# A change to a kernel

A Trainium2 kernel in Tile for eight cores. Each change is traced through the code before it is run; then its result is given, and at the end why.

## The inputs

From the reference program:

~~~python
D_MODEL = 2048
BATCH = 1
SEQ = 256
DEPTH = 1
D_MIX = D_MODEL
GM_GROUPS = 8
GM_DIM = 128
GM_WIDTH = GM_GROUPS * GM_DIM
CHUNK = 128
NA_HEADS = 16
HEAD_DIM = 64
NA_WIDTH = NA_HEADS * HEAD_DIM
IN_WIDTH = 2 * GM_WIDTH + 3 * NA_WIDTH
GRID_W = 64
NA_ROWS = 8
NA_COLS = 16
N_KEYS = 128
N_EXPERTS = N_KEYS * N_KEYS
PEER_HEADS = 8
PEER_QDIM = 256
PEER_QHALF = PEER_QDIM // 2
PEER_TOPK = 16
PEER_CHUNK = 128
ALPHA = (2.0 * DEPTH) ** 0.25
BETA = (8.0 * DEPTH) ** -0.25
LN_EPS = 1e-5
kernel_name = "hymba_gmlp_natten_peer_deepnorm"
_first_inputs = setup_float32
_narrow_inputs = setup_float32
~~~

The reference program's inputs, by name, type and shape, before any split over the cores:

~~~text
x: bfloat16 [1, 256, 2048]
w_in: bfloat16 [1, 2048, 5120]
b_in: bfloat16 [1, 5120]
v_norm_g: bfloat16 [1, 1024]
v_norm_b: bfloat16 [1, 1024]
w_spatial: bfloat16 [1, 8, 128, 128]
b_spatial: bfloat16 [1, 8, 128]
rpb: bfloat16 [1, 16, 15, 31]
w_out: bfloat16 [1, 2048, 2048]
b_out: bfloat16 [1, 2048]
ln1_g: bfloat16 [1, 2048]
ln1_b: bfloat16 [1, 2048]
peer_wq: bfloat16 [1, 2048, 2048]
peer_subkeys: bfloat16 [1, 8, 2, 128, 128]
peer_u: bfloat16 [1, 16384, 2048]
peer_v: bfloat16 [1, 16384, 2048]
ln2_g: bfloat16 [1, 2048]
ln2_b: bfloat16 [1, 2048]
~~~

## The kernel

This version passes the check below. Parts that the changes do not touch are left out, as marked.

~~~python
import ml_dtypes
import numpy as np
import concourse.bass as bass
from concourse import mybir
ALL = ("core_a", "core_b", "hbm")
ALPHA = 2.0 ** 0.25
EPS = 1e-5
BF = mybir.dt.bfloat16
F32 = mybir.dt.float32
I32 = mybir.dt.int32
OP = mybir.AluOpType
AF = mybir.ActivationFunctionType
GROUPS = [list(range(8))]
KB = 1024
def input_shard_spec():
    return {
        "w_spatial": (None, ALL, None, None),
        "b_spatial": (None, ALL, None),
        "v_norm_g": (None, ALL),
        "v_norm_b": (None, ALL),
        "rpb": (None, ALL, None, None),
        "w_out": (None, None, ALL),
# ... lines 23 to 27 left out
    }
def _window_mask():
    col = np.arange(64)
    start = np.clip(col - 8, 0, 48)
    kcol = np.arange(64)[None, :]
    inside = (kcol >= start[:, None]) & (kcol < start[:, None] + 16)
    m = np.where(inside, 0.0, -1e30).astype(np.float32)
    return np.concatenate([m[::-1], m[::-1]], axis=0)
def _codes():
    c = [b for b in range(16)] + [16 + b for b in range(8)]
    c += [a * 16 + b for a in (2, 3) for b in range(5)]
    c += [a * 16 + b for a in (4, 5, 6, 7) for b in range(3)]
    c += [a * 16 for a in range(8, 16)]
    return np.array(c, dtype=np.int32)
def kernel(tc, ins, outs):
    nc = tc.nc
    out = outs[0]
    V, A, G, T, S = nc.vector, nc.scalar, nc.gpsimd, nc.tensor, nc.sync
    codes = _codes()
    NC_ = len(codes)
# ... lines 48 to 61 left out
    with tc.sbuf_pool(name="sb", bufs=1) as sb, tc.psum_pool(name="ps", bufs=1) as ps:
        def at(kb, shape, dt=BF, name=None):
            return sb.tile(shape, dt, name=name, tag=name, offset=int(round(kb * KB)))
        def bank_a(shape, dt=F32, name="pa"):
            return ps.tile(shape, dt, name=name, tag="a", bufs=4)
        def bank_b(shape, dt=F32, name="pb"):
            return ps.tile(shape, dt, name=name, tag="b", bufs=4)
        def bc(ap, axis, shape):
            return ap.unsqueeze(axis).to_broadcast(shape)
        E0 = 64
# ... lines 72 to 77 left out
        ident2 = at(c0, [128, 2, 128], name="ident2")
        ident = ident2[:, 0, :]
        iota_bf = ident2[:, 1, :]
        pr = at(c0 + 0.5, [128, 3, 32], F32, name="pr")
        stg8 = at(c0 + 0.875, [128, 8, 12], F32, name="stg8")
        sm = at(c0 + 1.25, [128, 64], F32, name="sm")
# ... lines 84 to 92 left out
        skT = at(115, [128, 2, 128], F32, name="skT")
        xs = at(46, [128, 2, 256], name="xs")
        zr = at(c1 + 2.8125, [128, 8, 4, 16], name="zr")
        zT = at(56, [128, 2, 256], name="zT")
        zo = at(55, [128, 2, 256], name="zo")
        zsq = at(53, [128, 2, 256], F32, name="zsq")
        xTo = at(47, [128, 2, 256], name="xTo")
        sts = at(57, [128, 2, 2], F32, name="sts")
        stz = at(c0 + 1.5, [128, 8, 4], F32, name="stz")
        dg = at(148, [128, 2, 2, 128], F32, name="dg")
        ones32 = at(63, [128, 128], F32, name="ones32")
        brow = at(57.25, [1, 5, 128], name="brow")
        ones1 = at(58.5, [1, 256], name="ones1")
        onesf = at(59, [128, 128], name="onesf")
        rows = at(59.25, [32, 128], name="rows")
        rowv = at(62.25, [4, 128], name="rowv")
        lnV = at(62.75, [128, 4], F32, name="lnV")
        bsrow = at(59.5, [1, 128], name="bsrow")
        bor = at(59.75, [1, 256], name="bor")
        wsn = at(60.25, [128, 128], name="wsn")
        wsT = at(60.5, [128, 128], name="wsT")
        Cc = at(60.75, [128, 128], F32, name="Cc")
        bsb = at(61.25, [128, 128], F32, name="bsb")
        skn = at(61.75, [128, 2, 128], name="skn")
        qP = at(51, [128, 2, 256], name="qP")
# ... lines 118 to 121 left out
        xT = at(E0 + 28, [128, 16, 256], name="xT")
        wo = at(E0 + 36, [128, 16, 256], name="wo")
        mixg = [at(E0 + 44 + 4 * i, [128, 8, 256], name=f"mixg{i}") for i in range(2)]
        uT = at(m0, [128, 256], name="uT")
        kT = at(m0 + 1, [128, 256], name="kT")
        vg = at(m0 + 1.5, [128, 2, 128], F32, name="vg")
        vhat = at(m0 + 2.5, [128, 2, 128], name="vhat")
        vpad = at(m0 + 3, [128, 2, 2, 128], name="vpad")
        bias6 = at(m0 + 4, [128, 2, 6, 64], name="bias6")
        bm = at(m0 + 5.5, [128, 2, 6, 64], name="bm")
        PT = at(m0 + 9, [128, 2, 2, 256], name="PT")
        mixT = at(m0 + 11, [128, 2, 256], name="mixT")
        svs = at(52, [128, 256], F32, name="svs")
        pbuf4 = [at(48 + 0.5 * i, [128, 256], name=f"pbuf{i}") for i in range(4)]
        wq = at(140, [128, 16, 256], name="wq")
        gz = at(164, [128, 16, 258], name="gz")
        gzv = gz[:].rearrange("p (r j) c -> p j r c", j=2)
        W = at(172.5, [128, 16, 256], name="W")
        Gr = at(180.5, [128, 8, 16, 32], name="Gr")
        with tc.manual_schedule(engines={mybir.EngineType.PE, mybir.EngineType.SP, mybir.EngineType.DVE, mybir.EngineType.Activation, mybir.EngineType.Pool}):
            def after(inst, *froms):
                for f in froms:
                    tc.add_manual_dep(inst.ins, f.ins.name, mybir.DependencyInfo(mybir.DependencyClass.Sync, mybir.DependencyReason.DATA), reason="gate")
            S.dma_start(out=ident2[:].rearrange("p a b -> p (a b)"), in_=cb_d[:, 0:256])
            S.dma_start(out=xn[0][:], in_=ins["x"][0, 0:128, :])
            S.dma_start(out=xn[1][:], in_=ins["x"][0, 128:256, :])
            pid = S.partition_id()
            w_in = ins["w_in"][0].rearrange("(k p) (s c) -> p k s c", p=128, s=5)
            def w_load(s):
                S.dma_start(out=win[s][:], in_=w_in[:, :, s, bass.ds(pid * 128, 128)])
            w_load(2)
            b_in = ins["b_in"].rearrange("o (s c) -> o s c", s=5)
            S.dma_start(out=brow[:], in_=b_in[:, :, bass.ds(pid * 128, 128)])
            w_load(3)
            S.dma_start(out=cbt[:], in_=cb_d[:, 256:448])
            rp = ins["rpb"]
            for half, d0 in ((0, 5), (1, 4)):
                for h in range(2):
                    src = bass.AP(rp, h * 465 + d0 * 31 - 48, [[1, 64], [31, 6], [1, 64]])
                    S.dma_start(out=bias6[64 * half:64 * half + 64, h, :, :], in_=src)
            w_load(1)
            w_load(4)
            S.dma_start(out=rowv[0:1, :], in_=ins["v_norm_g"][0:1, :])
            S.dma_start(out=rowv[1:2, :], in_=ins["v_norm_b"][0:1, :])
            S.dma_start(out=rowv[2:4, :], in_=ins["ln1_g"][0, bass.ds(pid * 256, 256)].rearrange("(j c) -> j c", j=2))
            S.dma_start(out=bsrow[:], in_=ins["b_spatial"][0])
            S.dma_start(out=wsn[:], in_=ins["w_spatial"][0, 0])
            w_load(0)
            S.dma_start(out=xs[:], in_=ins["x"][0].rearrange("(a p) d -> p a d", p=128)[:, :, bass.ds(pid * 256, 256)])
            S.dma_start(out=bor[:], in_=ins["b_out"][0:1, :])
            S.dma_start(out=skn[:], in_=ins["peer_subkeys"][0, 0].rearrange("h n k -> n h k"))
            S.dma_start(out=rows[0:16, :], in_=ins["ln1_g"][0].rearrange("(k c) -> k c", k=16))
            S.dma_start(out=rows[16:32, :], in_=ins["ln1_b"][0].rearrange("(k c) -> k c", k=16))
            UT, UN, VT = [], [], {}
            ubase = (84, 88, 128, 132, 64, 68)
            def u_load(n, *gates):
                un = at(ubase[n % 6], [128, 2048], name=f"un{n}")
                UN.append(un)
                after(S.dma_start(out=un[:], in_=ins["peer_u"][0, n * 128:(n + 1) * 128, :]), *gates)
            def u_transpose(n, engines):
                ut = at(4 * n, [128, 16, 128], name=f"ut{n}")
                UT.append(ut)
                for half in range(2):
                    tp = bank_b([128, 8, 128], BF, name="tpu")
                    for kk in range(8):
                        k = 8 * half + kk
                        T.transpose(tp[:, kk, :], UN[n][:, k * 128:(k + 1) * 128], ident)
                    if engines[half] == "v":
                        V.tensor_copy(ut[:, 8 * half:8 * half + 8, :], tp[:])
                    else:
                        A.copy(ut[:, 8 * half:8 * half + 8, :], tp[:])
            def v_load(n, *gates):
                vt = at(E0 + 4 * n, [128, 2048], name=f"v{n}")
                VT[n] = vt
                after(S.dma_start(out=vt[:], in_=ins["peer_v"][0, n * 128:(n + 1) * 128, :]), *gates)
            G.memset(onesf[:], 1.0)
            G.memset(ones1[:], 1.0)
            G.memset(ones32[:], 1.0)
            V.tensor_copy(identf, ident)
            G.memset(expo[:], -0.5)
            G.memset(vpad[:], 0.0)
            G.memset(qP[:], 0.0)
            with tc.collective(
                replica_groups=GROUPS,
                shared_outs=[stg8[:], mixg[0][:], mixg[1][:], gzv[:, 0, :, 0:256], gzv[:, 1, :, 0:256], stz[:], zr[:], pr[:], Gr[:]],
                sems=9,
            ) as cc:
                warm = bank_a([128, 128], name="warm")
                for _ in range(20):
                    T.matmul(warm[:], onesf[:], onesf[:], start=True, stop=True)
                tps = [bank_b([128, 4, 256], BF, name="tp") for _ in range(4)]
                for a in range(2):
                    for k in range(16):
                        T.transpose(tps[k // 4][:, k % 4, a * 128:(a + 1) * 128], xn[a][:, k * 128:(k + 1) * 128], ident)
                for j in range(4):
                    if j % 2 == 0:
                        V.tensor_copy(xT[:, 4 * j:4 * j + 4, :], tps[j][:])
                    else:
                        A.copy(xT[:, 4 * j:4 * j + 4, :], tps[j][:])
                def proj_t(s, name):
                    p = bank_a([128, 256], name=name)
                    for k in range(16):
                        T.matmul(p[:], win[s][:, k, :], xT[:, k, :], start=(k == 0), stop=False)
                    T.matmul(p[:], brow[0:1, s, :], ones1[:], start=False, stop=True)
                    return p
                def proj_n(s, name):
                    p = bank_a([128, 2, 128], name=name)
                    for a in range(2):
                        for k in range(16):
                            T.matmul(p[:, a, :], xT[:, k, a * 128:(a + 1) * 128], win[s][:, k, :], start=(k == 0), stop=False)
                        T.matmul(p[:, a, :], ones1[0:1, 0:128], brow[0:1, s, :], start=False, stop=True)
                    return p
# ... lines 234 to 243 left out
                for i in range(4):
                    a, h = divmod(i, 2)
                    pS = bank_a([128, 256], name="pS")
                    pSs.append(pS)
                    sl = 2 if a == 0 else 0
                    T.matmul(pS[:], qP[:, h, a * 128:(a + 1) * 128], kT[:], start=True, stop=False)
                    T.matmul(pS[:], flip, bm[:, h, sl:sl + 4, :].rearrange("p i c -> p (i c)"), start=False, stop=True)
                for i in range(4):
                    V.tensor_reduce(am[:, i:i + 1], pSs[i][:], axis=mybir.AxisListType.X, op=OP.max, negate=True)
                    A.activation(pbuf4[i][:], pSs[i][:], AF.Exp, bias=am[:, i:i + 1], accum_out=am[:, 4 + i:5 + i])
                for i in range(4):
# ... lines 255 to 258 left out
                for a in range(2):
                    V.bn_stats(stv[:, a, :], vg[:, a, :])
                cc.remote_dma_broadcast_einops(stg8[:], stv[:].rearrange("p a s -> p (a s)"), remote_sem=cc.sems[0], repeat="R p f -> S p R f")
                cc.wait_inc(cc.sems[0], 16, acquire=[stg8[:]])
                for h in range(2):
                    tp = bank_b([128, 2, 256], BF, name="tpp")
                    for kt in range(2):
                        for a in range(2):
                            T.transpose(tp[:, kt, a * 128:(a + 1) * 128], pbuf4[2 * a + h][:, kt * 128:(kt + 1) * 128], ident)
                    gate = V.tensor_copy(PT[:, h], tp[:])
                tp = bank_b([128, 4], BF, name="tpr")
                T.transpose(tp[:], rowv[:], ident[0:4, 0:4])
                V.tensor_copy(lnV[:], tp[:])
                tp = bank_b([128, 128], BF, name="tpw")
                T.transpose(tp[:], wsn[:], ident)
                V.tensor_copy(wsT[:], tp[:])
                after(S.dma_start(out=wo[:], in_=ins["w_out"][0].rearrange("(k p) c -> p k c", p=128)), gate)
                pva = proj_n(4, "pva")
                for h in range(2):
                    A.copy(vpad[:, :, h, 64 * h:64 * h + 64], pva[:, :, 64 * h:64 * h + 64])
                pu = bank_a([128, 256], name="pu")
                psv = bank_b([128, 2, 128], name="psv")
                for k in range(16):
                    T.matmul(pu[:], win[0][:, k, :], xT[:, k, :], start=(k == 0), stop=False)
                    if k == 3:
                        pO = bank_a([128, 256], name="pO")
# ... lines 285 to 292 left out
                        V.tensor_copy(mixT[:, 1, :], pO[:])
                        cc.remote_dma_broadcast_einops(mixg[1][:], mixT[:, 1, :], remote_sem=cc.sems[1], repeat="R p f -> S p R f")
                        cc.wait_inc(cc.sems[1], 16, acquire=[mixg[1][:]])
                        prs = bank_b([128, 2, 128], name="prs")
                        T.matmul(prs[:, 0, :], onesf[:], wsT[:], start=True, stop=True)
                        T.matmul(prs[:, 1, :], ones1[0:1, 0:128], bsrow[:], start=True, stop=True)
                        for a in range(2):
                            V.tensor_scalar(vhat[:, a, :], vg[:, a, :], sm[:, 2 * a:2 * a + 1], sm[:, 6 + a:7 + a], op0=OP.subtract, op1=OP.mult)
                        V.tensor_copy(bsb[:], prs[:, 1, :])
                        V.scalar_tensor_tensor(Cc[:], prs[:, 0, :], lnV[:, 1:2], bsb[:], op0=OP.mult, op1=OP.add)
                    if k == 13:
                        for a in range(2):
                            T.matmul(psv[:, a, :], vhat[:, a, :], wsT[:], start=True, stop=True)
                T.matmul(pu[:], brow[0:1, 0, :], ones1[:], start=False, stop=True)
                A.activation(uT[:], pu[:], AF.Gelu)
                V.scalar_tensor_tensor(svs[:].rearrange("p (a c) -> p a c", a=2), psv[:], lnV[:, 0:1], bc(Cc[:], 1, [128, 2, 128]), op0=OP.mult, op1=OP.add)
                gate = V.tensor_tensor(mixT[:, 0, :], svs[:], uT[:], op=OP.mult)
                cc.remote_dma_broadcast_einops(mixg[0][:], mixT[:, 0, :], remote_sem=cc.sems[2], repeat="R p f -> S p R f")
                cc.wait_inc(cc.sems[2], 16, acquire=[mixg[0][:]])
                u_load(0, gate)
                u_load(1)
                tp = bank_b([128, 2, 256], BF, name="tpx")
                for j in range(2):
                    for a in range(2):
                        T.transpose(tp[:, j, a * 128:(a + 1) * 128], xs[:, a, j * 128:(j + 1) * 128], ident)
                A.copy(xTo[:], tp[:])
                tp = bank_b([128, 2, 16], BF, name="tpr")
                T.transpose(tp[:].rearrange("p s k -> p (s k)"), rows[:], ident[0:32, 0:32])
                A.copy(gz[:, :, 256:258].rearrange("p k s -> p s k"), tp[:])
                tp = bank_b([128, 2, 128], BF, name="tps")
                for f in range(2):
                    T.transpose(tp[:, f, :], skn[:, f, :], ident)
                A.copy(skT[:], tp[:])
                pzs = [bank_a([128, 256], name="pz") for _ in range(2)]
                for j in range(2):
                    T.matmul(pzs[j][:], bor[0:1, j * 128:(j + 1) * 128], ones1[:], start=True, stop=False)
                    for r in range(8):
                        T.matmul(pzs[j][:], wo[:, 8 + r, j * 128:(j + 1) * 128], mixg[1][:, r, :], start=False, stop=False)
                pst = bank_b([128, 2, 2], name="pst")
                for j in range(2):
                    for r in range(8):
                        T.matmul(pzs[j][:], wo[:, r, j * 128:(j + 1) * 128], mixg[0][:, r, :], start=False, stop=(r == 7))
                    V.scalar_tensor_tensor(zT[:, j, :], xTo[:, j, :], ALPHA, pzs[j][:], op0=OP.mult, op1=OP.add)
                    V.tensor_scalar(zo[:, j, :], zT[:, j, :], lnV[:, 2 + j:3 + j], None, op0=OP.mult)
                    A.activation(zsq[:, j, :], zT[:, j, :], AF.Square)
                    cc.remote_dma_broadcast_einops(gzv[:, j, :, 0:256], zo[:, j, :], remote_sem=cc.sems[3 + j], repeat="R p f -> S p R f")
                    cc.wait_inc(cc.sems[3 + j], 16, acquire=[gzv[:, j, :, 0:256]])
                u_transpose(0, "va")
                for a in range(2):
                    for j in range(2):
                        T.matmul(pst[:, a, 0:1], zT[:, j, a * 128:(a + 1) * 128], onesf[:, 0:1], start=(j == 0), stop=(j == 1))
                    for j in range(2):
                        T.matmul(pst[:, a, 1:2], zsq[:, j, a * 128:(a + 1) * 128], ones32[:, 0:1], start=(j == 0), stop=(j == 1))
                gate = V.tensor_scalar(sts[:], pst[:], 1.0 / 2048, None, op0=OP.mult)
                cc.remote_dma_broadcast_einops(stz[:], sts[:].rearrange("p a s -> p (a s)"), remote_sem=cc.sems[5], repeat="R p f -> S p R f")
                cc.wait_inc(cc.sems[5], 16, acquire=[stz[:]])
                after(S.dma_start(out=wq[:], in_=ins["peer_wq"][0].rearrange("(k p) c -> p k c", p=128)), gate)
                u_load(2)
                S.dma_start(out=cwt[:], in_=ci_d[:])
                for n in range(3, 8):
                    u_load(n)
                for n, m in zip(range(8, 16), (2, 3, 4, 7, 8, 9, 10, 11)):
                    u_load(n)
                    v_load(m)
                korder = [2 * r + j for j in range(2) for r in range(8)]
                S4 = sm[:, 8:12]
# ... lines 359 to 366 left out
                for a in range(2):
                    V.tensor_scalar(dg[:, 1, a, :], identf, sm[:, 16 + a:17 + a], None, op0=OP.mult)
                def spread():
                    for i, dst in enumerate((nmu, rsb)):
                        pb = bank_b([128, 256], name="pb")
                        T.matmul(pb[:], ones32[:], dg[:, i].rearrange("p a t -> p (a t)"), start=True, stop=True)
                        V.tensor_copy(dst[:], pb[:])
                gelu = []
                late = {9: 0, 10: 1, 11: 5, 12: 6, 13: 12, 14: 13, 15: 14}
                hc = [at(c1 + 3.875 + 0.03125 * i, [128, 2], F32, name=f"hc{i}") for i in range(3)]
                hs = [at(122 + i, [128, 256], F32, name=f"hs{i}") for i in range(2)]
                def hidden(n):
                    ph = bank_a([128, 258], name="ph")
                    for j, k in enumerate(korder):
                        T.matmul(ph[:], UT[n][:, k, :], gz[:, k, :], start=(j == 0), stop=(j == 15))
                    return ph
                def hidden_out(n, ph):
                    c, t = hc[n % 3], hs[n % 2]
                    V.tensor_copy(c[:], ph[:, 256:258])
                    V.scalar_tensor_tensor(t[:], nmu[:], c[:, 0:1], ph[:, 0:256], op0=OP.mult, op1=OP.add)
                    G.tensor_tensor(t[:], t[:], rsb[:], op=OP.mult)
                    gelu.append(A.activation(W[:, n, :], t[:], AF.Gelu, bias=c[:, 1:2]))
                    if n in late:
                        v_load(late[n], gelu[n])
                u_transpose(1, "aa")
                ph0 = hidden(0)
                ph1 = hidden(1)
                spread()
                hidden_out(0, ph0)
                hidden_out(1, ph1)
                cc.remote_dma_broadcast_einops(zr[:], zT[:].rearrange("p j (a t) -> p (j a) t", a=2), remote_sem=cc.sems[8], rearrange="R p q (S t) -> S p R q t")
                cc.wait_inc(cc.sems[8], 16, acquire=[zr[:]])
                t0 = 120
                qTs = at(t0, [128, 2, 256], F32, name="qTs")
                picks = at(112, [16, 3, 256], F32, name="picks")
                pqs = [bank_a([128, 258], name="pqs") for _ in range(2)]
                for f in range(2):
                    for j, k in enumerate(korder):
                        T.matmul(pqs[f][:], wq[:, k, f * 128:(f + 1) * 128], gz[:, k, :], start=(j == 0), stop=(j == 15))
                for f in range(2):
                    c = hc[2 - 2 * f]
                    V.tensor_copy(c[:], pqs[f][:, 256:258])
                    V.scalar_tensor_tensor(qTs[:, f, :], nmu[:], c[:, 0:1], pqs[f][:, 0:256], op0=OP.mult, op1=OP.add)
                    V.tensor_tensor(qTs[:, f, :], qTs[:, f, :], rsb[:], op=OP.mult)
                    V.tensor_scalar(qTs[:, f, :], qTs[:, f, :], c[:, 1:2], None, op0=OP.add)
                u_transpose(2, "va")
                u_transpose(3, "aa")
                pk3s = []
                def topk(a):
                    pss = bank_a([128, 2, 128], name="pss")
                    for f in range(2):
                        T.matmul(pss[:, f, :], qTs[:, f, a * 128:(a + 1) * 128], skT[:, f, :], start=True, stop=True)
                    b0 = 116 + 8 * a
                    ee = at(b0, [128, 2, 128], I32, name=f"ee{a}")
                    mr = at(b0 + 1, [128, 128], F32, name=f"mr{a}")
                    v16 = at(b0 + 1.5, [128, 2, 16], F32, name=f"v16{a}")
                    idx = at(b0 + 1.625, [128, 2, 16], I32, name=f"idx{a}")
                    idxf = at(b0 + 1.75, [128, 2, 16], BF, name=f"idxf{a}")
                    cand = at(b0 + 1.875, [128, 64], F32, name=f"cand{a}")
                    cnd2 = at(b0 + 2.125, [128, 64], F32, name=f"cnd2{a}")
                    c16 = at(b0 + 2.375, [128, 16], F32, name=f"c16{a}")
                    ab = at(b0 + 2.4375, [128, 2, 16], I32, name=f"ab{a}")
                    abf = at(b0 + 2.5625, [128, 2, 16], BF, name=f"abf{a}")
                    pk3 = at(b0 + 2.6875, [128, 3, 16], F32, name=f"pk3{a}")
                    ge = at(b0 + 2.875, [128, 24], F32, name=f"ge{a}")
                    eq = at(b0 + 3, [128, 2, 16, 16], BF, name=f"eq{a}")
                    V.scalar_tensor_tensor(ee[:], pss[:].bitcast(I32), -128, bc(iotai[:, 0:128], 1, [128, 2, 128]), op0=OP.bitwise_and, op1=OP.bitwise_or)
                    yield
# ... lines 435 to 481 left out
                    yield
                    pk3s.append(pk3)
                gens = [topk(a) for a in range(2)]
                for g in gens:
# ... lines 486 to 488 left out
                for n in range(2, 4):
                    phs.append(hidden(n))
                    u_transpose(2 + n, "aa")
                for i, _ in enumerate(zipped):
                    if i == 8:
                        hidden_out(2, phs[0])
                    if i == 20:
                        hidden_out(3, phs[1])
                for g in gens:
                    for _ in g:
                        pass
                ph4 = hidden(4)
                u_transpose(6, "aa")
                ph5 = hidden(5)
                for a in range(2):
                    pkp = bank_a([16, 3, 128], name="pkp")
                    for f in range(3):
                        T.transpose(pkp[:, f, :], pk3s[a][:, f, :], identf)
                    (V.tensor_copy, A.copy)[a](picks[:, :, a * 128:(a + 1) * 128], pkp[:])
                cc.remote_dma_broadcast_einops(pr[:], picks[:], remote_sem=cc.sems[6], rearrange="R k c (S t) -> S (R k) c t")
                cc.wait_inc(cc.sems[6], 16, acquire=[pr[:]])
                OH1 = at(148, [128, 32, 128], name="OH1")
                OH2 = at(156, [128, 32, 128], name="OH2")
                Gs = at(140, [128, 128, 32], name="Gs")
                def one_hots(b):
                    for t in range(4 * b, 4 * b + 4):
                        V.tensor_scalar(OH2[:, t, :], iota_bf, pr[:, 1, t:t + 1], None, op0=OP.is_equal)
                        V.tensor_scalar(OH1[:, t, :], iota_bf, pr[:, 0, t:t + 1], pr[:, 2, t:t + 1], op0=OP.is_equal, op1=OP.mult)
                def gates(b):
                    pg = bank_a([128, 4, 128], name="pg")
                    for i in range(4):
                        T.matmul(pg[:, i, :], OH2[:, 4 * b + i, :], OH1[:, 4 * b + i, :], start=True, stop=True)
                    A.copy(Gs[:, :, 4 * b:4 * b + 4].rearrange("p n t -> p t n"), pg[:])
                batches = {5: (0,), 6: (1, 2), 7: (3,), 8: (4, 5), 9: (6,), 10: (7,)}
                hidden_out(4, ph4)
                for n in range(5, 12):
                    hidden_out(n, ph5 if n == 5 else hidden(n))
                    u_transpose(2 + n, "aa")
                    for b in batches.get(n - 1, ()):
                        gates(b)
                    for b in batches.get(n, ()):
                        one_hots(b)
                cc.remote_dma_broadcast_einops(Gr[:], Gs[:], remote_sem=cc.sems[7], rearrange="R p (S n) t -> S p R n t")
                cc.wait_inc(cc.sems[7], 16, acquire=[Gr[:]])
                def weigh(*ns):
                    for n in ns:
                        w3 = W[:, n, :].rearrange("p (r t) -> p r t", r=8)
                        V.tensor_tensor(w3, w3, Gr[:, :, n, :], op=OP.mult)
                vorder = (2, 3, 4, 7, 8, 9, 10, 11, 0, 1, 5, 6, 12, 13, 14, 15)
                for n in range(12, 16):
                    hidden_out(n, hidden(n))
                    if n == 13:
                        weigh(*vorder[:4])
                    if n == 14:
                        weigh(*vorder[4:8])
                    if n < 14:
                        u_transpose(2 + n, "aa")
                weigh(*vorder[8:])
                v_load(15)
            ys = {(0, 0): at(0, [128, 8, 256], name="ys0"),
                  (1, 0): at(4, [128, 8, 192], name="ys10"),
                  (1, 1): at(7, [128, 8, 64], name="ys11")}
            parts = {0: ((0, 4),), 1: ((0, 3), (3, 4))}
            yr = {(0, 0): at(8, [128, 8, 256], name="yr0"),
                  (1, 0): at(12, [128, 8, 192], name="yr10"),
                  (1, 1): at(15, [128, 8, 64], name="yr11")}
# ... lines 555 to 567 left out
            zr2 = at(36, [128, 4, 128], name="zr2")
            zn = at(35, [128, 2, 256], name="zn")
            for i, nm in enumerate(("ln1_g", "ln1_b", "ln2_g", "ln2_b")):
                S.dma_start(out=lnr[:, i, :], in_=bass.AP(ins[nm], 0, [[0, 16], [256, 8], [1, 256]]))
            with tc.collective(
                replica_groups=GROUPS, shared_outs=[t_[:] for t_ in list(yr.values()) + og + og1], sems=6
            ) as cc:
                def expand(a, part, bank, mid={}):
                    s0, s1 = parts[a][part]
                    py = [bank([128, 512], name="py") for _ in range(s0, s1)]
# ... lines 578 to 592 left out
                    cc.remote_dma_broadcast_einops(dst[:], mine[:].rearrange("p c f -> p (c f)"), remote_sem=sem, rearrange="R (S a) (c f) -> S (a c) R f", sizes=dict(c=8))
                    cc.wait_inc(sem, 16, acquire=[dst[:]])
                def reduce(a, part):
                    s0, s1 = parts[a][part]
                    sl = slice(64 * s0, 64 * s1)
                    src = yr[a, part][:]
                    psum = bank_a([128, 64 * (s1 - s0)], name="psum")
                    for r in range(8):
                        T.matmul(psum[:], ident, src[:, r, :], start=(r == 0), stop=(r == 7))
                    tot = psum[:]
                    V.scalar_tensor_tensor(z2[a][:, sl], res[:, a, sl], ALPHA, tot, op0=OP.mult, op1=OP.add, accum_out=st[a][:, part, 0:1])
                    V.scalar_tensor_tensor(sq[:, sl], z2[a][:, sl], 1.0, z2[a][:, sl], op0=OP.mult, op1=OP.mult, accum_out=st[a][:, part, 1:2])
                    if part == 0:
                        V.tensor_scalar(st[a][:, 0, 1:2], st[a][:, 0, 1:2], 256.0 * EPS, None, op0=OP.add)
                def finish(a):
                    pm = bank_a([128, 2], name="pm")
                    np_ = len(parts[a])
# ... lines 610 to 618 left out
                    if a == 0:
                        cc.remote_dma_broadcast_einops(og[0][:], on[0][:], remote_sem=cc.sems[3], repeat="R (a c) f -> S (R a) (c f)", sizes=dict(c=8))
                        cc.wait_inc(cc.sems[3], 16, acquire=[og[0][:]])
                        S.dma_start(out=out[0, 0:128, :], in_=og[0][:])
                    else:
                        rows = out[0, 128:256, :].rearrange("(r h a) f -> h r a f", r=8, h=2)
                        for h in range(2):
                            cc.remote_dma_broadcast_einops(og1[h][:], on[1][64 * h:64 * h + 64, :], remote_sem=cc.sems[4 + h], repeat="R (a c) f -> S (R a) (c f)", sizes=dict(c=8))
                        for h in range(2):
                            cc.wait_inc(cc.sems[4 + h], 16, acquire=[og1[h][:]])
                            (S, A)[h].dma_start(out=rows[h], in_=og1[h][:])
                st6 = at(33.5, [128, 2, 6], F32, name="st6")
                def residual_in():
                    tp = bank_b([128, 2, 2, 128], BF, name="tpn")
                    for a in range(2):
                        for j in range(2):
                            T.transpose(tp[:, a, j, :], zr2[:, 2 * j + a, :], ident)
                    A.copy(zn[:], tp[:].rearrange("p a j c -> p a (j c)"))
                    for a in range(2):
                        s_ = sm[:, 32 + 8 * a:40 + 8 * a]
                        V.bn_stats(st6[:, a, :], zn[:, a, :])
                        V.bn_aggr(s_[:, 0:2], st6[:, a, :])
                        V.scalar_tensor_tensor(s_[:, 1:2], s_[:, 0:1], s_[:, 0:1], s_[:, 1:2], op0=OP.mult, op1=OP.add)
                def residual_out():
                    pm = bank_b([128, 2, 2], name="pm1")
                    for a in range(2):
                        s_ = sm[:, 32 + 8 * a:40 + 8 * a]
                        T.matmul(pm[:, a, :], blk, s_[:, 0:2], start=True, stop=True)
                    for a in range(2):
                        s_ = sm[:, 32 + 8 * a:40 + 8 * a]
# ... lines 649 to 652 left out
                    for a in range(2):
                        s_ = sm[:, 32 + 8 * a:40 + 8 * a]
                        V.tensor_scalar(res[:, a, :], zn[:, a, :], s_[:, 0:1], s_[:, 4:5], op0=OP.subtract, op1=OP.mult)
                        V.tensor_tensor(res[:, a, :], res[:, a, :], lnr[:, 0, :], op=OP.mult)
                        V.tensor_tensor(res[:, a, :], res[:, a, :], lnr[:, 1, :], op=OP.add)
                for q in range(4):
                    V.tensor_copy(zr2[:, q, :].rearrange("p (t r) -> p t r", r=8), zr[:, :, q, :].rearrange("p r t -> p t r"))
                expand(0, 0, bank_a, {3: residual_in, 7: residual_out})
                expand(1, 0, bank_b, {5: lambda: reduce(0, 0), 8: lambda: finish(0)})
                expand(1, 1, bank_b)
                reduce(1, 0)
                reduce(1, 1)
                finish(1)
~~~

## The check

Each version is built for the chip and then run in the instruction-level simulator with its race detector on. The run must end, and the outputs must be finite and agree with the reference within bounds. A version can fail by a data race, a semaphore race, a deadlock, NaN or inf, wrong values, a read of memory that it has not written, or a refusal by the build. The simulator fills memory that was never written with NaN and refuses most reads of bytes that still belong to an earlier tile. Tile gives a tile its slot at its first write; tiles of one tag take their slots in the order in which the code first writes them, while other ready work may be reordered; a deadlock over slots is found when the kernel is built.

## Change 1, to the kernel above

~~~diff
--- before.py
+++ after.py
@@ -104,8 +104,9 @@
         brow = at(57.25, [1, 5, 128], name="brow")
         ones1 = at(58.5, [1, 256], name="ones1")
         onesf = at(59, [128, 128], name="onesf")
-        rows = at(59.25, [32, 128], name="rows")
-        rowv = at(62.25, [4, 128], name="rowv")
+        rows = at(59.25, [128, 2, 16], name="rows")
+        rowg = at(58, [1, 256], name="rowg")
+        rowv = at(62.25, [2, 128], name="rowv")
         lnV = at(62.75, [128, 4], F32, name="lnV")
         bsrow = at(59.5, [1, 128], name="bsrow")
         bor = at(59.75, [1, 256], name="bor")
@@ -135,7 +136,7 @@
         pbuf4 = [at(48 + 0.5 * i, [128, 256], name=f"pbuf{i}") for i in range(4)]
         wq = at(140, [128, 16, 256], name="wq")
         gz = at(164, [128, 16, 258], name="gz")
-        gzv = gz[:].rearrange("p (r j) c -> p j r c", j=2)
+        gzv = gz[:].rearrange("p (k j) c -> p j k c", j=2)
         W = at(172.5, [128, 16, 256], name="W")
         Gr = at(180.5, [128, 8, 16, 32], name="Gr")
         with tc.manual_schedule(engines={mybir.EngineType.PE, mybir.EngineType.SP, mybir.EngineType.DVE, mybir.EngineType.Activation, mybir.EngineType.Pool}):
@@ -163,29 +164,42 @@
             w_load(4)
             S.dma_start(out=rowv[0:1, :], in_=ins["v_norm_g"][0:1, :])
             S.dma_start(out=rowv[1:2, :], in_=ins["v_norm_b"][0:1, :])
-            S.dma_start(out=rowv[2:4, :], in_=ins["ln1_g"][0, bass.ds(pid * 256, 256)].rearrange("(j c) -> j c", j=2))
+            S.dma_start(out=rowg[:], in_=ins["ln1_g"][0:1, bass.ds(pid * 256, 256)])
             S.dma_start(out=bsrow[:], in_=ins["b_spatial"][0])
             S.dma_start(out=wsn[:], in_=ins["w_spatial"][0, 0])
             w_load(0)
             S.dma_start(out=xs[:], in_=ins["x"][0].rearrange("(a p) d -> p a d", p=128)[:, :, bass.ds(pid * 256, 256)])
             S.dma_start(out=bor[:], in_=ins["b_out"][0:1, :])
             S.dma_start(out=skn[:], in_=ins["peer_subkeys"][0, 0].rearrange("h n k -> n h k"))
-            S.dma_start(out=rows[0:16, :], in_=ins["ln1_g"][0].rearrange("(k c) -> k c", k=16))
-            S.dma_start(out=rows[16:32, :], in_=ins["ln1_b"][0].rearrange("(k c) -> k c", k=16))
-            UT, UN, VT = [], [], {}
+            S.dma_start(out=rows[:, 0, :], in_=ins["ln1_g"][0].rearrange("(p k) -> p k", k=16))
+            S.dma_start(out=rows[:, 1, :], in_=ins["ln1_b"][0].rearrange("(p k) -> p k", k=16))
+            UT, UN, VT = {}, [], {}
             ubase = (84, 88, 128, 132, 64, 68)
+            blockwise = (2, 7, 8, 12, 13, 14, 15)
             def u_load(n, *gates):
-                un = at(ubase[n % 6], [128, 2048], name=f"un{n}")
+                src = ins["peer_u"][0, n * 128:(n + 1) * 128, :]
+                if n in blockwise:
+                    un = at(ubase[n % 6], [128, 4, 512], name=f"un{n}")
+                    for i in range(4):
+                        after(S.dma_start(out=un[32 * i:32 * i + 32, :, :], in_=src[:, 512 * i:512 * i + 512].rearrange("(g b) c -> b g c", b=32)), *gates)
+                else:
+                    un = at(ubase[n % 6], [128, 2048], name=f"un{n}")
+                    after(S.dma_start(out=un[:], in_=src), *gates)
                 UN.append(un)
-                after(S.dma_start(out=un[:], in_=ins["peer_u"][0, n * 128:(n + 1) * 128, :]), *gates)
+            def u_blocks(n):
+                ut = at(4 * n, [128, 16, 128], name=f"ut{n}")
+                UT[n] = ut
+                for g in range(4):
+                    V.transpose(ut[:, :, 32 * g:32 * g + 32], UN[n][:, g, :].rearrange("p (a k) -> p k a", k=16))
             def u_transpose(n, engines):
+                if n in blockwise:
+                    return u_blocks(n)
                 ut = at(4 * n, [128, 16, 128], name=f"ut{n}")
-                UT.append(ut)
+                UT[n] = ut
                 for half in range(2):
                     tp = bank_b([128, 8, 128], BF, name="tpu")
                     for kk in range(8):
-                        k = 8 * half + kk
-                        T.transpose(tp[:, kk, :], UN[n][:, k * 128:(k + 1) * 128], ident)
+                        T.transpose(tp[:, kk, :], UN[n][:, 8 * half + kk::16], ident)
                     if engines[half] == "v":
                         V.tensor_copy(ut[:, 8 * half:8 * half + 8, :], tp[:])
                     else:
@@ -267,7 +281,9 @@
                             T.transpose(tp[:, kt, a * 128:(a + 1) * 128], pbuf4[2 * a + h][:, kt * 128:(kt + 1) * 128], ident)
                     gate = V.tensor_copy(PT[:, h], tp[:])
                 tp = bank_b([128, 4], BF, name="tpr")
-                T.transpose(tp[:], rowv[:], ident[0:4, 0:4])
+                T.transpose(tp[:, 0:2], rowv[:], ident[0:2, 0:2])
+                for j in range(2):
+                    T.transpose(tp[:, 2 + j:3 + j], rowg[0:1, j::2], ident[0:1, 0:1])
                 V.tensor_copy(lnV[:], tp[:])
                 tp = bank_b([128, 128], BF, name="tpw")
                 T.transpose(tp[:], wsn[:], ident)
@@ -314,28 +330,26 @@
                 tp = bank_b([128, 2, 256], BF, name="tpx")
                 for j in range(2):
                     for a in range(2):
-                        T.transpose(tp[:, j, a * 128:(a + 1) * 128], xs[:, a, j * 128:(j + 1) * 128], ident)
+                        T.transpose(tp[:, j, a * 128:(a + 1) * 128], xs[:, a, j::2], ident)
                 A.copy(xTo[:], tp[:])
-                tp = bank_b([128, 2, 16], BF, name="tpr")
-                T.transpose(tp[:].rearrange("p s k -> p (s k)"), rows[:], ident[0:32, 0:32])
-                A.copy(gz[:, :, 256:258].rearrange("p k s -> p s k"), tp[:])
+                A.copy(gz[:, :, 256:258].rearrange("p k s -> p s k"), rows[:])
                 tp = bank_b([128, 2, 128], BF, name="tps")
                 for f in range(2):
                     T.transpose(tp[:, f, :], skn[:, f, :], ident)
                 A.copy(skT[:], tp[:])
                 pzs = [bank_a([128, 256], name="pz") for _ in range(2)]
                 for j in range(2):
-                    T.matmul(pzs[j][:], bor[0:1, j * 128:(j + 1) * 128], ones1[:], start=True, stop=False)
+                    T.matmul(pzs[j][:], bor[0:1, j::2], ones1[:], start=True, stop=False)
                     for r in range(8):
-                        T.matmul(pzs[j][:], wo[:, 8 + r, j * 128:(j + 1) * 128], mixg[1][:, r, :], start=False, stop=False)
+                        T.matmul(pzs[j][:], wo[:, 8 + r, j::2], mixg[1][:, r, :], start=False, stop=False)
                 pst = bank_b([128, 2, 2], name="pst")
                 for j in range(2):
                     for r in range(8):
-                        T.matmul(pzs[j][:], wo[:, r, j * 128:(j + 1) * 128], mixg[0][:, r, :], start=False, stop=(r == 7))
+                        T.matmul(pzs[j][:], wo[:, r, j::2], mixg[0][:, r, :], start=False, stop=(r == 7))
                     V.scalar_tensor_tensor(zT[:, j, :], xTo[:, j, :], ALPHA, pzs[j][:], op0=OP.mult, op1=OP.add)
                     V.tensor_scalar(zo[:, j, :], zT[:, j, :], lnV[:, 2 + j:3 + j], None, op0=OP.mult)
                     A.activation(zsq[:, j, :], zT[:, j, :], AF.Square)
-                    cc.remote_dma_broadcast_einops(gzv[:, j, :, 0:256], zo[:, j, :], remote_sem=cc.sems[3 + j], repeat="R p f -> S p R f")
+                    cc.remote_dma_broadcast_einops(gzv[:, j, :, 0:256], zo[:, j, :], remote_sem=cc.sems[3 + j], repeat="R (p k) t -> S (R p) k t", sizes=dict(k=8))
                     cc.wait_inc(cc.sems[3 + j], 16, acquire=[gzv[:, j, :, 0:256]])
                 u_transpose(0, "va")
                 for a in range(2):
@@ -346,7 +360,7 @@
                 gate = V.tensor_scalar(sts[:], pst[:], 1.0 / 2048, None, op0=OP.mult)
                 cc.remote_dma_broadcast_einops(stz[:], sts[:].rearrange("p a s -> p (a s)"), remote_sem=cc.sems[5], repeat="R p f -> S p R f")
                 cc.wait_inc(cc.sems[5], 16, acquire=[stz[:]])
-                after(S.dma_start(out=wq[:], in_=ins["peer_wq"][0].rearrange("(k p) c -> p k c", p=128)), gate)
+                after(S.dma_start(out=wq[:], in_=ins["peer_wq"][0].rearrange("(p k) c -> p k c", p=128)), gate)
                 u_load(2)
                 S.dma_start(out=cwt[:], in_=ci_d[:])
                 for n in range(3, 8):
@@ -394,6 +408,7 @@
                 spread()
                 hidden_out(0, ph0)
                 hidden_out(1, ph1)
+                u_transpose(2, "vv")
                 cc.remote_dma_broadcast_einops(zr[:], zT[:].rearrange("p j (a t) -> p (j a) t", a=2), remote_sem=cc.sems[8], rearrange="R p q (S t) -> S p R q t")
                 cc.wait_inc(cc.sems[8], 16, acquire=[zr[:]])
                 t0 = 120
@@ -409,7 +424,6 @@
                     V.scalar_tensor_tensor(qTs[:, f, :], nmu[:], c[:, 0:1], pqs[f][:, 0:256], op0=OP.mult, op1=OP.add)
                     V.tensor_tensor(qTs[:, f, :], qTs[:, f, :], rsb[:], op=OP.mult)
                     V.tensor_scalar(qTs[:, f, :], qTs[:, f, :], c[:, 1:2], None, op0=OP.add)
-                u_transpose(2, "va")
                 u_transpose(3, "aa")
                 pk3s = []
                 def topk(a):
@@ -505,6 +519,10 @@
                     for f in range(3):
                         T.transpose(pkp[:, f, :], pk3s[a][:, f, :], identf)
                     (V.tensor_copy, A.copy)[a](picks[:, :, a * 128:(a + 1) * 128], pkp[:])
+                hidden_out(4, ph4)
+                u_transpose(7, "vv")
+                hidden_out(5, ph5)
+                u_transpose(8, "vv")
                 cc.remote_dma_broadcast_einops(pr[:], picks[:], remote_sem=cc.sems[6], rearrange="R k c (S t) -> S (R k) c t")
                 cc.wait_inc(cc.sems[6], 16, acquire=[pr[:]])
                 OH1 = at(148, [128, 32, 128], name="OH1")
@@ -512,22 +530,23 @@
                 Gs = at(140, [128, 128, 32], name="Gs")
                 def one_hots(b):
                     for t in range(4 * b, 4 * b + 4):
-                        V.tensor_scalar(OH2[:, t, :], iota_bf, pr[:, 1, t:t + 1], None, op0=OP.is_equal)
+                        G.tensor_scalar(OH2[:, t, :], iota_bf, pr[:, 1, t:t + 1], None, op0=OP.is_equal)
                         V.tensor_scalar(OH1[:, t, :], iota_bf, pr[:, 0, t:t + 1], pr[:, 2, t:t + 1], op0=OP.is_equal, op1=OP.mult)
                 def gates(b):
                     pg = bank_a([128, 4, 128], name="pg")
                     for i in range(4):
                         T.matmul(pg[:, i, :], OH2[:, 4 * b + i, :], OH1[:, 4 * b + i, :], start=True, stop=True)
                     A.copy(Gs[:, :, 4 * b:4 * b + 4].rearrange("p n t -> p t n"), pg[:])
-                batches = {5: (0,), 6: (1, 2), 7: (3,), 8: (4, 5), 9: (6,), 10: (7,)}
-                hidden_out(4, ph4)
-                for n in range(5, 12):
-                    hidden_out(n, ph5 if n == 5 else hidden(n))
-                    u_transpose(2 + n, "aa")
+                batches = {6: (0,), 7: (1, 2), 8: (3, 4), 9: (5, 6), 10: (7,)}
+                ahead = {6: 9, 7: 10, 8: 11, 10: 12, 11: 13}
+                for n in range(6, 12):
+                    hidden_out(n, hidden(n))
                     for b in batches.get(n - 1, ()):
                         gates(b)
                     for b in batches.get(n, ()):
                         one_hots(b)
+                    if n in ahead:
+                        u_transpose(ahead[n], "aa")
                 cc.remote_dma_broadcast_einops(Gr[:], Gs[:], remote_sem=cc.sems[7], rearrange="R p (S n) t -> S p R n t")
                 cc.wait_inc(cc.sems[7], 16, acquire=[Gr[:]])
                 def weigh(*ns):
@@ -537,12 +556,12 @@
                 vorder = (2, 3, 4, 7, 8, 9, 10, 11, 0, 1, 5, 6, 12, 13, 14, 15)
                 for n in range(12, 16):
                     hidden_out(n, hidden(n))
+                    if n < 14:
+                        u_transpose(2 + n, "vv")
                     if n == 13:
                         weigh(*vorder[:4])
                     if n == 14:
                         weigh(*vorder[4:8])
-                    if n < 14:
-                        u_transpose(2 + n, "aa")
                 weigh(*vorder[8:])
                 v_load(15)
             ys = {(0, 0): at(0, [128, 8, 256], name="ys0"),
@@ -633,7 +652,7 @@
                     for a in range(2):
                         for j in range(2):
                             T.transpose(tp[:, a, j, :], zr2[:, 2 * j + a, :], ident)
-                    A.copy(zn[:], tp[:].rearrange("p a j c -> p a (j c)"))
+                    A.copy(zn[:].rearrange("p a (c j) -> p a j c", j=2), tp[:])
                     for a in range(2):
                         s_ = sm[:, 32 + 8 * a:40 + 8 * a]
                         V.bn_stats(st6[:, a, :], zn[:, a, :])
~~~

### Trace

1. Hunks in order.
 - Tile list: `rows` becomes [128,2,16] at 59.25; new `rowg` [1,256] at 58; `rowv` shrinks to [2,128].
 - `gzv` is regrouped from `(r j)` to `(k j)`.
 - SP loads: `rowg` replaces the load of `rowv[2:4]`; `rows` is loaded as `(p k)`.
 - `UT` becomes a dict. `u_load` gets a four-DMA form for `blockwise`, `u_blocks` uses `V.transpose`, and `u_transpose` reads columns with step 16.
 - `tpr`: one transpose of `rowv` and two of `rowg`, each into one column.
 - `xs`, `bor`, `wo` are read with `j::2`; `gz[:, :, 256:258]` is copied from `rows`; the `gzv` broadcast lands by `(R p) k`.
 - `wq` is loaded as `(p k)`.
 - `u_transpose` calls for 2, 7, 8 and 9 to 15 move.
 - `OH2` goes to `G`; `batches` gets other entries and `ahead` is new.
 - The `zn` copy interleaves j.

2. Tile list, in bytes. `brow = at(57.25, [1, 5, 128])` is bf16: start 58624, length 5·128·2 = 1280, end 59904 = 58.5 KiB. `ones1` starts exactly at 58.5. `rowg = at(58, [1, 256])` starts at 59392, length 512, end 59904. So `rowg` occupies bytes 768 to 1279 of `brow`, which are elements 384 to 639: `brow[0, 3, :]` and `brow[0, 4, :]`. Both tiles use partition 0. `rows` takes 64 bytes from 59.25 and stays below `bsrow` at 59.5. `rowv` keeps its 256 bytes per partition at 62.25 and ends at 62.5, below `lnV`. Question carried on: is `brow` finished when `rowg` is first written?

3. Accessors of `brow`. It is written by `S.dma_start(out=brow[:], ...)` after `w_load(2)`. `proj_n(4, "pva")` reads it with `brow[0:1, s, :]`, s = 4. Its last printed read is `T.matmul(pu[:], brow[0:1, 0, :], ones1[:], start=False, stop=True)`, after the sixteen-trip `pu` loop. A tile is released only after all its accessors, so `rowg` cannot get its bytes before that matmul.

4. Accessors of `rowg`. It is written by the SP DMA `S.dma_start(out=rowg[:], ...)`, between the `rowv` loads and `w_load(0)`. It is read by `T.transpose(tp[:, 2 + j:3 + j], rowg[0:1, j::2], ident[0:1, 0:1])`, which stands on PE before `proj_n(4, "pva")` and before the `pu` loop. `manual_schedule` names both PE and SP, so neither stream is reordered around this.

5. The waits by hand.
 - SP reaches the `rowg` DMA. It needs the release of `brow`, hence the last `pu` matmul.
 - That matmul follows `T.matmul(pu[:], win[0][:, k, :], ...)`, and `win[0]` comes from `w_load(0)`, which stands behind the `rowg` DMA on SP. First cycle: `rowg` DMA → `pu` → `w_load(0)` → `rowg` DMA.
 - PE reaches the `rowg` transposes, which need the `rowg` DMA. The last `brow` matmul is behind them on PE. Second cycle, independent of SP's order.

 Nothing releases `brow` earlier. Tile resolves overlap by slot release, so the outcome is a cycle that it finds at build. Were the slot given without waiting, `brow` rows 3 and 4 would hold ln1_g values when `proj_n(4, "pva")` adds its bias.

6. Remaining places: the two single-column transposes. `tp` is bf16; `tp[:, 2:3]` starts at byte 4 and `tp[:, 3:4]` at byte 6. The Trainium skill's PSUM page says that a transpose of 2-byte elements writes 4-byte words and pairs a last slot without a partner with zero. j = 0 puts its value in slot 2 and zero in slot 3; j = 1 puts its value in slot 3 and zero in slot 2. `lnV[:, 2]` would then be 0 on the chip, so the `zo` sent for j = 0 would be zero. Whether the simulator models this is not settled here. It is a second fault behind the first.

7. Index layout. Local column l of core R is 256R + l, with l = 2c + j. `xs[:, a, j::2]`, `bor[0:1, j::2]` and `wo[..., j::2]` all put c on the partition. The broadcast splits c = 8p' + k' and lands at partition 16R + p', slot k'. `gzv` at j, k' is `gz[:, 2k' + j, :]`. So d = 256R + 16p' + 2k' + j = 16·(16R + p') + (2k' + j), which is p·16 + k. Core 7, c = 127, j = 1 gives p = 127, k = 15, d = 2047. `wq` as `(p k)`, `rows` as `(p k)` and `UN[n][:, 8 * half + kk::16]` use the same d. These agree.

8. `u_blocks`. The load puts `src[32g + b, 512i + c]` at `un[32i + b, g, c]`. With c = 16a + k, transposing 32×32 blocks gives `ut[32i + a, k, 32g + b] = src[32g + b, 512i + 16a + k]`, and 512i + 16a + k = 16·(32i + a) + k. The last trip, i = 3, a = 31, gives partition 127. The vector-engine page states that the DVE transposes only 32×32 blocks within SBUF, and this use needs exactly that. Four loads of 32 partitions cover all 128 before any read.

9. Order of the `ut` tiles. `hidden(4)` and `hidden(5)` use tiles transposed beside `hidden(2)` and `hidden(3)`; 6 is transposed before `ph5`. 7 and 8 come before the loop from 6 to 11. `ahead` makes 9, 10, 11 at n = 6, 7, 8, then 12 and 13 at 10 and 11; 14 and 15 follow at 12 and 13. Each precedes its `hidden`. For input slots, `un12` at 84 is read at n = 10 before `v_load(5)` at gelu 11, and `un13` at 88 at n = 11 before `v_load(6)` at gelu 12. These close.

10. `OH2` on Pool reads `iota_bf` and `pr`, both in SBUF, so the PSUM ban on GpSimd is not touched. `gates(b)` runs one trip after `one_hots(b)`: batch 0 is made at n = 6 and consumed at n = 7; batch 7 is made at 10 and consumed at 11, before the `Gr` broadcast. The `zn` copy puts (j, c) at 2c + j, matching l. This closes.

11. Weighing. The layout algebra holds, but `rowg` covers the second part of the live `brow`. Its write and its PE read both stand ahead of the last `brow` read in streams that keep their order, so the cycle is there on every schedule. The zeroed transpose column needs a run to be seen and ranks behind it. The forecast is a deadlock over the `rowg` and `brow` bytes, found at build.

Verdict before the run: it deadlocks (chance of passing: 4 in 100).

### Result

The version deadlocked.

~~~text
concourse.bass_interp.DeadlockException: Deadlock detected!
Tile rowg_125 (needed by I-186, InstDMACopy from kernel.py::167) is waiting for a slot of tag 'rowg' (without tag= or offset=, a tile's tag is its name) of pool 'sb' (bufs=1); live tiles on the bytes of that tag's free slots: brow_121.
If tiles on the same bytes must be live at the same time, give one of them other bytes, for example with offset= or a larger ring window.
Core 0, ins I-187, InstDMACopy from kernel.py::168 deadlocked waiting for instruction I-186, InstDMACopy from kernel.py::167 to start in instruction I-187
Core 0, ins I-188, InstDMACopy from kernel.py::169 deadlocked waiting for instruction I-187, InstDMACopy from kernel.py::168 to start in instruction I-188
Core 0, ins I-189, InstDMACopy from kernel.py::152 deadlocked waiting for instruction I-186, InstDMACopy from kernel.py::167 to start in instruction I-189
Core 0, ins I-189, InstDMACopy from kernel.py::152 deadlocked waiting for instruction I-188, InstDMACopy from kernel.py::169 to start in instruction I-189
Core 0, ins I-190, InstDMACopy from kernel.py::171 deadlocked waiting for instruction I-189, InstDMACopy from kernel.py::152 to start in instruction I-190
Core 0, ins I-191, InstDMACopy from kernel.py::172 deadlocked waiting for instruction I-190, InstDMACopy from kernel.py::171 to start in instruction I-191
Core 0, ins I-192, InstDMACopy from kernel.py::173 deadlocked waiting for instruction I-191, InstDMACopy from kernel.py::172 to start in instruction I-192
Core 0, ins I-193, InstDMACopy from kernel.py::174 deadlocked waiting for instruction I-192, InstDMACopy from kernel.py::173 to start in instruction I-193
Core 0, ins I-194, InstDMACopy from kernel.py::175 deadlocked waiting for instruction I-193, InstDMACopy from kernel.py::174 to start in instruction I-194
Core 0, ins I-405, InstMatmult from kernel.py::286 deadlocked waiting for instruction I-186, InstDMACopy from kernels/tile_own_9
~~~

## Trying a fix

Steps 2 to 5 found this: rowg_125, first written by I-186, waits for brow_121, and I-187 queues behind it; the message is cut at I-405. rowg needs 512 bytes idle until its transposes: those of Cc, written later. Step 6's column pairing is mended too.

~~~diff
--- before.py
+++ after.py
@@ -106,5 +106,5 @@
         onesf = at(59, [128, 128], name="onesf")
         rows = at(59.25, [128, 2, 16], name="rows")
-        rowg = at(58, [1, 256], name="rowg")
+        rowg = at(60.75, [1, 256], name="rowg")
         rowv = at(62.25, [2, 128], name="rowv")
         lnV = at(62.75, [128, 4], F32, name="lnV")
@@ -281,9 +281,10 @@
                             T.transpose(tp[:, kt, a * 128:(a + 1) * 128], pbuf4[2 * a + h][:, kt * 128:(kt + 1) * 128], ident)
                     gate = V.tensor_copy(PT[:, h], tp[:])
-                tp = bank_b([128, 4], BF, name="tpr")
+                tp = bank_b([128, 6], BF, name="tpr")
                 T.transpose(tp[:, 0:2], rowv[:], ident[0:2, 0:2])
                 for j in range(2):
-                    T.transpose(tp[:, 2 + j:3 + j], rowg[0:1, j::2], ident[0:1, 0:1])
-                V.tensor_copy(lnV[:], tp[:])
+                    T.transpose(tp[:, 2 + 2 * j:3 + 2 * j], rowg[0:1, j::2], ident[0:1, 0:1])
+                V.tensor_copy(lnV[:, 0:2], tp[:, 0:2])
+                V.tensor_copy(lnV[:, 2:4], tp[:, 2:6:2])
                 tp = bank_b([128, 128], BF, name="tpw")
                 T.transpose(tp[:], wsn[:], ident)
~~~

rowg fills 60.75 to 61.25 exactly, between wsT and bsb. Its reads precede Cc's first write on every path, so no wait turns back. Slots 2 and 4 of tpr each start a word, so the zero partner falls in unread slot 3 or 5. A left-out tile on those bytes, the blockwise V.transpose and the Pool OH2 remain untested risks, and they hold the odds near two in three. Chance of passing: 66 in 100.

The patched version passed the check.

The run confirms that the build orders all instructions with `rowg` on the bytes of `Cc`, that no left-out tile there blocks it, and that the outputs pass in the simulator; no chip ran it. The patch cures the fault and gives up no overlap: `Cc` is written after the `lnV` copies, themselves behind the transposes. `bsb` at 61.25 offers 512 bytes too. The `tpr` spacing was not run alone, so this run does not show whether the check needs it.

## Why change 1 failed

Tiles that must be live at the same time may not share bytes; the later-written one waits for the earlier one's last use. The rule comes from the message. Before the change these `ln1_g` values went into `rowv[2:4, :]`, inside a tile that no printed tile written earlier overlaps, and that version passed, so their load waited for nothing that stood behind it.

The spacing in `tpr` plays no part in the deadlock. It gives each single-column bf16 transpose its own 4-byte word, as the Trainium skill's PSUM page calls for.

On a chip. The build stops while the instructions are being ordered, so no program exists and nothing reaches a chip.

The trace in hindsight. Steps 2 to 5 decided it, and their numbers hold when recounted: the byte overlap, the last printed `brow` read and the two cycles.

Step 6 raised a second fault, the zeroed `lnV[:, 2]`. The failing build never ran it; by the skill page the pairing is as the step says. The patched version does not have it: columns 2 and 4 start at bytes 4 and 8, and the copy reads `tp[:, 2:6:2]`. Whether the simulator models the pairing remains unsettled, since the old columns were not run.

Step 5 also named the case "Were the slot given without waiting"; the message settles that the slot waits.

To carry over. When a new tile is placed at a fixed offset, add up in bytes the tiles around it, and where one overlaps, check whether that tile's last read, or a load that feeds it, stands behind the new tile's write or reads on the same in-order queues.
